# A change to a kernel

A Trainium2 kernel in raw Bass. Each change is traced through the code before it is run; then its result is given, and at the end why.

## The inputs

From the reference program:

~~~python
D_MODEL = 1024
BATCH = 1
SEQ = 256
DEPTH = 2
CHUNK = 64
N_A_LAYERS = DEPTH // 2
N_B_LAYERS = DEPTH - N_A_LAYERS
N_DENSE_LAYERS = (DEPTH + 1) // 2
N_MOE_LAYERS = DEPTH // 2
A_QK_DIM = 64
A_V_DIM = 2 * A_QK_DIM
A_HEADS = D_MODEL // (2 * A_QK_DIM)
A_QK_WIDTH = A_HEADS * 2 * A_QK_DIM
A_V_WIDTH = A_HEADS * A_V_DIM
B_HEAD_DIM = 64
B_Q_HEADS = D_MODEL // B_HEAD_DIM
B_KV_HEADS = 4
B_GROUP = B_Q_HEADS // B_KV_HEADS
WINDOW = 128
WINDOW_CHUNKS = WINDOW // CHUNK
BAND = WINDOW_CHUNKS * CHUNK
N_BUCKETS = 32
MAX_DISTANCE = 128
N_BIAS_HEADS = B_Q_HEADS
D_FF = 2816
N_EXPERTS = 8
TOP_K = 2
D_EXPERT = 3584
Q_BLOCK = 128
MOE_BLOCK = 256
ADA_SCALE = 0.5
EPS = 1e-6
NEG_INF = -1e30
kernel_name = "yoco_diffattn_swa_sink_moe_encoder"
_drawn_inputs = setup_inputs
def setup_inputs(seed: int = 0) -> dict:
    key = jax.random.key(seed)
    ks = iter(jax.random.split(key, 40))
    D = D_MODEL
    def w(shape, fan_in, scale=1.0):
        return jax.random.normal(next(ks), shape, jnp.float32) * (scale * fan_in ** -0.5)
    def gain(shape):
        return 1.0 + 0.05 * jax.random.normal(next(ks), shape, jnp.float32)
    def small(shape, s):
        return s * jax.random.normal(next(ks), shape, jnp.float32)
    return {
        "x": jax.random.normal(next(ks), (BATCH, SEQ, D), jnp.float32),
        "c": jax.random.normal(next(ks), (BATCH, D), jnp.float32),
        "ada_w": w((DEPTH, D, 6 * D), D, ADA_SCALE),
        "ada_b": small((DEPTH, 6 * D), 0.02),
        "norm_attn": gain((DEPTH, D)),
        "norm_ffn": gain((DEPTH, D)),
        "rel_bias": small((N_BUCKETS, N_BIAS_HEADS), 0.5),
        "a_w_qkv": w((N_A_LAYERS, D, 2 * A_QK_WIDTH + A_V_WIDTH), D),
        "a_q_norm": gain((N_A_LAYERS, A_QK_DIM)),
        "a_k_norm": gain((N_A_LAYERS, A_QK_DIM)),
        "a_lambda": small((N_A_LAYERS, 4, A_QK_DIM), 0.1),
        "a_subln": gain((N_A_LAYERS, A_V_DIM)),
        "a_w_o": w((N_A_LAYERS, A_V_WIDTH, D), A_V_WIDTH),
        "kv_ada_w": w((D, 2 * D), D, ADA_SCALE),
        "kv_ada_b": small((2 * D,), 0.02),
        "kv_norm": gain((D,)),
        "kv_w": w((D, 2 * B_KV_HEADS * B_HEAD_DIM), D),
        "kv_k_norm": gain((B_HEAD_DIM,)),
        "b_w_q": w((N_B_LAYERS, D, B_Q_HEADS * B_HEAD_DIM), D),
        "b_q_norm": gain((N_B_LAYERS, B_HEAD_DIM)),
        "b_sinks": small((N_B_LAYERS, B_Q_HEADS), 0.5),
        "b_w_o": w((N_B_LAYERS, B_Q_HEADS * B_HEAD_DIM, D), B_Q_HEADS * B_HEAD_DIM),
        "ffn_w_in": w((N_DENSE_LAYERS, D, 2 * D_FF), D),
        "ffn_w_out": w((N_DENSE_LAYERS, D_FF, D), D_FF),
        "moe_router_w": w((N_MOE_LAYERS, D, N_EXPERTS), D),
        "moe_router_b": small((N_MOE_LAYERS, N_EXPERTS), 0.01),
        "moe_w_in": w((N_MOE_LAYERS, N_EXPERTS, D, 2 * D_EXPERT), D),
        "moe_w_out": w((N_MOE_LAYERS, N_EXPERTS, D_EXPERT, D), D_EXPERT),
    }
def setup_inputs(seed=0):
    import zlib
    import numpy as np
    out = dict(_drawn_inputs(seed))
    spreads = {}
    factors = {'norm_attn': 3.619,
     'a_q_norm': 5.012,
     'a_k_norm': 6.124,
     'a_subln': 2.823,
     'kv_ada_b': 4.77,
     'kv_norm': 3.817,
     'kv_k_norm': 7.118,
     'b_q_norm': 8.0,
     'b_sinks': 8.0,
     'moe_router_b': 13.69}
    for name, (base, spread) in spreads.items():
        noise = np.random.default_rng([zlib.crc32(name.encode()), seed]).standard_normal(out[name].shape)
        drawn = base * np.exp(spread * noise) if base else spread * noise
        out[name] = __import__('jax').numpy.asarray(drawn.astype(out[name].dtype))
    for name, factor in factors.items():
        out[name] = (out[name] * factor).astype(out[name].dtype)
    return out
~~~

## The kernel

This version passes the check below. Parts that the changes do not touch are left out, as marked.

~~~python
import math
from contextlib import ExitStack
import concourse.bass as bass
import numpy as np
from concourse import mybir
ALU = mybir.AluOpType
ACT = mybir.ActivationFunctionType
AX = mybir.AxisListType.X
F32 = mybir.dt.float32
F32R = mybir.dt.float32r
I32 = mybir.dt.int32
P = 128
D = 1024
KT = D // P
TB = 2
# ... lines 16 to 24 left out
N_EXP = 8
D_EXP = 3584
EC = 512
E_STEPS = D_EXP // EC
# ... lines 29 to 42 left out
U_MOE = U_BO + KT
E_IN = KT
E_OUT = EC // P
E_UNITS = E_IN + E_OUT
MOE_STEPS = N_EXP * E_STEPS
U_END = U_MOE + MOE_STEPS * E_UNITS
MOD0 = (0, 1, 2, 3, 4, 6)
MOD1 = (0, 1, 2, 3, 4, 5)
# ... lines 51 to 55 left out
CST_IDENT, CST_TRI, CST_IOTA, CST_ONES, CST_LOWER = 0, 128, 256, 384, 512
CST_COLS = 512 + N_EXP * N_EXP
class Units:
    def __init__(self, first, turn=0, per_turn=0):
        assert per_turn % RAW_SLOTS == 0
        self.first, self.turn, self.per = first, turn, per_turn
    def raw(self, k):
        return (self.first + k) % RAW_SLOTS
    def split(self, k):
        return (self.first + k) % SPLIT_SLOTS
    def count(self, k):
        return self.turn * self.per + (self.first + k) if self.per else self.first + k
    def landed(self, k):
        n = 16 * ((self.first + k) // RAW_SLOTS + 1)
        return self.turn * (16 * self.per // RAW_SLOTS) + n if self.per else n
class Chain:
    def __init__(self, engine, sem):
        self.engine, self.sem, self.n, self.base = engine, sem, 0, None
    def __call__(self, instruction):
        instruction.then_inc(self.sem, 1)
        self.n += 1
        self.engine.wait_ge(self.sem, self.n if self.base is None else self.base + self.n)
def chunk_dynamic(turn):
    return not isinstance(turn, int)
def trunk(nc, t):
    ctx = ExitStack()
    with ctx:
        def sb(name, shape, dtype=F32):
            return ctx.enter_context(nc.sbuf_tensor(name, shape, dtype))
        def sem(name):
            return ctx.enter_context(nc.semaphore(name))
        WRAW = sb("WRAW", [P, RAW_SLOTS, UNIT])
        WHI = sb("WHI", [P, SPLIT_SLOTS, UNIT], F32R)
        WLO = sb("WLO", [P, SPLIT_SLOTS, UNIT], F32R)
        MOD = sb("MOD", [P, 9, D])
        SHR = sb("SHR", [P, 4 * D])
        X = sb("X", [P, TB, D])
        H = sb("H", [P, TB, D])
        HT_HI = sb("HT_HI", [P, KT, TB * P], F32R)
        HT_LO = sb("HT_LO", [P, KT, TB * P], F32R)
# ... lines 96 to 98 left out
        W4 = sb("W4", [P, D])
        S = sb("S", [P, 2, 2, 256])
        CST = sb("CST", [P, CST_COLS])
# ... lines 102 to 108 left out
        wr_lo = sb("wr_lo", [P, KT * N_EXP], F32R)
        rb = sb("rb", [P, N_EXP])
        ss = sb("ss", [P, TB, 16])
        nx = sb("nx", [P, TB, 2])
        sm = sb("sm", [P, S_BUFS, 16])
# ... lines 114 to 120 stand in the diff
        iota = CST[:, CST_IOTA:CST_IOTA + P]
        ones = CST[:, CST_ONES:CST_ONES + P]
        ADA = SHR[:, :].rearrange("p (s n) -> p s n", s=ADA_SLOTS)
# ... lines 124 to 139 left out
        FACT = Q[:, 0, 512:1024].rearrange("p (i f) -> p i f", i=TB)
        KBT = MOD[:, 7, :].rearrange("p (j k) -> p j k", j=4)
        KV = MOD[:, 8, :].rearrange("p (i n) -> p i n", i=TB)
# ... lines 143 to 156 stand in the diff
            return ap.bitcast(F32)
        w_landed = [sem(f"w_landed{r}") for r in range(RAW_SLOTS)]
# ... lines 159 to 161 left out
        w_used = sem("w_used")
# ... lines 163 to 168 left out
        cst_landed = sem("cst_landed")
# ... lines 170 to 187 left out
        h_ready = sem("h_ready")
# ... lines 189 to 215 left out
        r_shift = sem("r_shift")
        r_exp = sem("r_exp")
# ... lines 218 to 226 stand in the diff
        xt_ready = sem("xt_ready")
# ... lines 228 to 236 stand in the diff
        x_v = t["x"].rearrange("b (i p) d -> p (b i) d", p=P)
        out_v = t["out"].rearrange("b (i p) d -> p (b i) d", p=P)
        ffin_v = t["ffn_w_in"].rearrange("l (u k p) (c f) -> (l u) p k c f", k=2, p=P, c=2)
        ein_v = t["moe_w_in"].rearrange("l e (k p) (c j f) -> (l e) j k p c f", p=P, c=2, j=E_STEPS)
# ... lines 241 to 250 stand in the diff
            with nc.allow_non_contiguous_dma(reason="short rows of c"):
                sp.dma_start(condT[:, :], t["c"].rearrange("b (p k) -> p (b k)", p=P)).then_inc(c_landed, 16)
            sp.wait_ge(mod_clear, 1)
            sp.dma_start(MOD[0:1, 0:2, :], t["ada_b"][0:1, 0:2 * D].rearrange("o (c n) -> o c n", c=2)
                         ).then_inc(modb_first, 16)
            sp.dma_start(X[:, :, :], x_v).then_inc(x_landed, 16)
            sp.dma_start(CST[:, :], t["cst"]).then_inc(cst_landed, 16)
            sp.wait_ge(ada_used, 2 * KT - 1)
            def load(u, k, src, first_round=False, dst_shape=None):
                if not first_round:
                    sp.wait_ge(w_lo, u.count(k - RAW_SLOTS) + 1)
                dst = WRAW[:, u.raw(k), :]
                if dst_shape is not None:
                    dst = dst.rearrange(*dst_shape[0], **dst_shape[1])
                sp.dma_start(dst, src).then_inc(w_landed[u.raw(k)], 16)
# ... lines 266 to 273 left out
            def ff_load_in(u, k0, s):
                for k in range(FF_IN):
                    sp.wait_ge(w_lo, u.count(k0 + k - RAW_SLOTS) + 1)
                    r = u.raw(k0 + k)
                    for kt, landed in enumerate((w_landed[r], w_landed_b[r])):
                        sp.dma_start(WRAW[:, r, kt * 512:kt * 512 + 512].rearrange("p (c f) -> p c f", c=2),
                                     ffin_v[k][:, kt, :, bass.ds(s * FC, FC)]).then_inc(landed, 16)
# ... lines 281 to 305 left out
            def moe_loads(p):
                base = U_MOE + p * MOE_STEPS * E_UNITS
                e_load_in(Units(base), 0, 0, 0)
                base += E_IN
                with sp.Fori(0, N_EXP - 1) as e:
# ... lines 311 to 316 left out
                    e_load_out(u, E_IN, e * E_STEPS + (E_STEPS - 1))
                e = N_EXP - 1
                with sp.Fori(0, E_STEPS - 1) as j:
                    u = Units(base, e * E_STEPS + j, E_UNITS)
# ... lines 321 to 337 stand in the diff
                for k in range(KT):
                    n = chunk * KT + k
                    if not (first and k < ADA_SLOTS):
                        pool.wait_ge(ada_used, turn * KT + (n - ADA_SLOTS + 1) if chunk_dynamic(turn)
# ... lines 342 to 345 left out
            for rows in (MOD[:, 2:5, :], MOD[:, 6, :]):
                pool.memset(rows, 0.0).then_inc(mod_cleared, 1)
# ... lines 348 to 350 left out
            pool.dma_start(MOD[0:1, 6, :], t["ada_b"][0:1, 5 * D:6 * D]).then_inc(modb_landed, 16)
            for c in range(1, ADA_EARLY):
                ada_load(c, t["ada_w"][0], c * D)
            for j in range(TOEP_SLOTS):
                pool.wait_ge(toep_dram[j], 16 * (NBIAS // TOEP_SLOTS + (j < NBIAS % TOEP_SLOTS)))
            pool.wait_ge(ada_used, ADA_EARLY * KT)
            bias_src = bass.AP(TOEP, P - 1, [[SPAN - 1, P], [P * SPAN, NBIAS], [1, 2 * P]])
# ... lines 358 to 363 stand in the diff
            for rows in (MOD[:, 0:2, :], MOD[:, 5, :], MOD[:, 7:9, :]):
                pool.memset(rows, 0.0).then_inc(mod_cleared, 1)
            pool.wait_ge(h_ready, 3 * TB)
# ... lines 367 to 384 left out
            pool.memset(BIAS[0:64, :, 192:256], NEG).then_inc(bias_masked, 1)
            pool.memset(BIAS[0:64, :, 0:64], NEG).then_inc(bias_masked, 1)
# ... lines 387 to 406 stand in the diff
            def pair(b):
                return PS[:, b:b + 2, :].rearrange("p b n -> p (b n)")
            def hi(u, *units):
                for k in units:
                    act.wait_ge(w_landed[u.raw(k)], u.landed(k))
                    if u.first + k >= SPLIT_SLOTS:
                        act.wait_ge(w_used, u.count(k - SPLIT_SLOTS) + 1)
                    nc.scalar.activation(WHI[:, u.split(k), :], WRAW[:, u.raw(k), :], ACT.Copy
                                         ).then_inc(w_hi, 1)
            def hi_ff_in(u, units, turn, s0=False):
                first_step = [Units(U_FF).raw(k) for k in range(FF_IN)]
                for k in units:
                    r = u.raw(k)
                    act.wait_ge(w_landed_b[r], 16 if s0 else turn * 16 + (32 if r in first_step else 16))
# ... lines 421 to 437 left out
            def mod_rows(slot, bank, halves_before):
                act.wait_ge(mod_sum, halves_before + 2)
                nc.scalar.activation(MOD[:, slot, :], pair(bank), ACT.Copy).then_inc(mod_ready, 2)
            def ht_his(use, scale=None):
                for b in range(4):
                    act.wait_ge(ht_psum, 4 * use + b + 1)
                    nc.scalar.activation(
                        HT_HI[:, 2 * b:2 * b + 2, :].rearrange("p k s -> p (k s)"), PS[:, b, :], ACT.Copy,
                        **({} if scale is None else dict(scale=scale))).then_inc(ht_hi, 1)
            def transposed(first, dst_of, col, banks, total):
                for n, bank in enumerate(banks):
                    act.wait_ge(total, first + n + 1)
                    nc.scalar.activation(dst_of(n), PS[:, bank, :], ACT.Copy, scale=gcol[:, col:col + 1]
                                         ).then_inc(qkt_ready if total is qkt_psum else kbt_ready, 1)
# ... lines 452 to 495 left out
            small = [
# ... lines 497 to 567 left out
            def mod_half(slot, chunk, half):
                act.wait_ge(mod_sum, chunk * 2 + (2 * ADA_EARLY + 1 + half))
                row = MOD[:, bass.ds(slot, 1), half * 512:half * 512 + 512].rearrange("p o n -> p (o n)")
                nc.scalar.activation(row, PS[:, 3, :], ACT.Copy).then_inc(mod_ready, 1)
# ... lines 572 to 600 left out
            act.wait_ge(w_used, U_BQ)
# ... lines 602 to 609 left out
            act.wait_ge(w_used, U_BO)
# ... lines 611 to 616 left out
            nc.scalar.activation(wr_hi[:, :], wr[:, :], ACT.Copy).then_inc(wr_hi_ready, 1)
# ... lines 618 to 623 left out
            nc.scalar.activation(by_expert, PS[0:N_EXP, 4, 0:TB * P], ACT.Copy).then_inc(r_sbuf, 1)
            act.wait_ge(r_shift, 1)
            nc.scalar.activation(rt[:, 3, :], rt[:, 3, :], ACT.Exp).then_inc(r_exp, 1)
# ... lines 627 to 636 stand in the diff
                        act.wait_ge(w_used, last)
                    nc.scalar.activation(XT_HI.rearrange("p k s -> p (k s)"), pair(5), ACT.Copy
                                         ).then_inc(xt_hi, 1)
                def silu(u, k):
                    act.wait_ge(w_used, u.count(k) + 1)
                    nc.scalar.activation(ESIL, PS[:, 0, :], ACT.Silu).then_inc(e_silu, 1)
                def at(s):
                    act.wait_ge(e_at_psum, s + (steps0 + 1))
                    nc.scalar.activation(AT_HI[:, :], PS[:, 2, :], ACT.Copy).then_inc(e_at_hi, 1)
                def step(u, s):
                    hi(u, *range(0, 7))
# ... lines 648 to 656 stand in the diff
                base += E_IN
                silu(Units(base), -1)
                with act.Fori(0, N_EXP - 1) as e:
# ... lines 660 to 678 stand in the diff
        def _(dve):
            chain = Chain(dve, dve_chain)
            V_ = nc.vector
            def bc(ap, n):
                return ap.unsqueeze(2).broadcast_to([ap.shape[0], ap.shape[1], n])
            def lo(u, *units):
                for k in units:
                    dve.wait_ge(w_hi, u.count(k) + 1)
                    V_.tensor_tensor(WLO[:, u.split(k), :], WRAW[:, u.raw(k), :],
                                     f32(WHI[:, u.split(k), :]), ALU.subtract).then_inc(w_lo, 1)
            def products(n0, row, ks):
                for k in ks:
# ... lines 691 to 693 left out
                    V_.scalar_tensor_tensor(row, ADA[:, k % ADA_SLOTS, :], condT[:, k:k + 1], row,
                                            ALU.mult, ALU.add).then_inc(ada_used, 1)
# ... lines 696 to 705 left out
            def fold(scale_slot, scale, gains):
# ... lines 707 to 710 left out
                V_.scalar_tensor_tensor(MOD[:, scale_slot, :], scale, 1.0, GB,
                                        ALU.add, ALU.mult).then_inc(gain_used, 1)
            def norm(scale_slot, shift, gains):
                dve.wait_ge(gain_used, gains)
                for i in range(TB):
                    chain(V_.scalar_tensor_tensor(H[:, i, :], X[:, i, :], nx[:, i, 1:2], MOD[:, scale_slot, :],
                                                  ALU.mult, ALU.mult))
                    V_.tensor_tensor(H[:, i, :], H[:, i, :], shift, ALU.add
                                     ).then_inc(h_ready, 1)
            def ht_los(use, scale=None):
                for b in range(4):
                    dve.wait_ge(ht_hi, 4 * use + b + 1)
                    dst = HT_LO[:, 2 * b:2 * b + 2, :].rearrange("p k s -> p (k s)")
                    high = f32(HT_HI[:, 2 * b:2 * b + 2, :].rearrange("p k s -> p (k s)"))
                    if scale is None:
                        V_.tensor_tensor(dst, PS[:, b, :], high, ALU.subtract).then_inc(ht_lo, 1)
# ... lines 727 to 729 left out
            def head_norm(count, heads, width, src_of, dst_of, done, squares_wide=None):
                for i in range(TB):
                    dve.wait_ge(sq_ready, count + i + 1)
                    chain(V_.tensor_reduce(ss[:, i, 0:heads],
                                           W4[:, 0:heads * width].rearrange("p (h d) -> p h d", h=heads),
                                           axis=AX, op=ALU.add))
                    V_.tensor_scalar(ss[:, i, 0:heads], ss[:, i, 0:heads], 1.0 / width, EPS,
                                     ALU.mult, ALU.add).then_inc(var_ready, 1)
# ... lines 738 to 789 left out
            def pair(b):
                return PS[:, b:b + 2, :].rearrange("p b n -> p (b n)")
# ... lines 792 to 894 left out
            dve.wait_ge(w_used, U_KV)
# ... lines 896 to 918 left out
            dve.wait_ge(w_used, U_MOE)
# ... lines 920 to 922 left out
            norm(MOD1[4], MOD[:, MOD1[3], :], 5)
            ht_los(6)
            lo(u, 20, 21)
            def tok_e(n):
# ... lines 927 to 933 stand in the diff
            shape4 = [P, TB, N_EXP, N_EXP]
            above = W4[:, 0:128].rearrange("p (i e f) -> p i e f", i=TB, e=N_EXP)
            equal = W4[:, 128:256].rearrange("p (i e f) -> p i e f", i=TB, e=N_EXP)
            other, own = logits.unsqueeze(2).broadcast_to(shape4), logits.unsqueeze(3).broadcast_to(shape4)
            lower = CST[:, CST_LOWER:].rearrange("p (e f) -> p e f", e=N_EXP).unsqueeze(1).broadcast_to(shape4)
# ... lines 939 to 945 left out
            V_.tensor_tensor(ex, logits, bc(small[:, 0:2], N_EXP), ALU.subtract).then_inc(r_shift, 1)
# ... lines 947 to 951 left out
            chain(V_.tensor_tensor(wt, ex, bc(small[:, 4:6], N_EXP), ALU.mult))
            dve.wait_ge(pos_psum, 1)
            chain(V_.tensor_copy(rt[:, 5, :], PS[:, 6, 0:16]))
            chain(V_.tensor_reduce(small[0:1, 6:7], PS[0:1, 6, 16:24], axis=AX, op=ALU.max))
            V_.tensor_scalar(flag[:, :], small[0:1, 6:7], float(P), None, ALU.is_gt).then_inc(flag_ready, 1)
# ... lines 957 to 972 stand in the diff
                                     f32(XT_HI.rearrange("p k s -> p (k s)")), ALU.subtract).then_inc(xt_ready, 1)
                def act(s):
                    dve.wait_ge(e_silu, s + (steps0 + 1))
                    V_.tensor_tensor(EACT, ESIL, PS[:, 1, :], ALU.mult).then_inc(e_act, 1)
# ... lines 977 to 1028 stand in the diff
                return nc.tensor.matmul(out, a, b, start=start, stop=stop)
            def split_mm(out, a_hi, a_lo, w_hi_ap, w_lo_ap, start, stop):
                mm(out, a_hi, w_hi_ap, start, False)
                mm(out, a_hi, w_lo_ap, False, False)
                return mm(out, a_lo, w_hi_ap, False, stop)
            def split_ready(u, k):
                pe.wait_ge(w_lo, u.count(k) + 1)
            def project(u, k0, bank):
                for k in range(KT):
                    split_ready(u, k0 + k)
                    s = u.split(k0 + k)
                    for i in range(TB):
                        rows = slice(i * P, i * P + P)
# ... lines 1042 to 1045 left out
                    last.then_inc(w_used, 1)
            def ht_transposes(src, ready, counts):
                for i in range(TB):
                    pe.wait_ge(ready, counts[i])
                    for k in range(KT):
                        at = (k % 2) * 256 + i * P
# ... lines 1052 to 1062 left out
            def attention(a):
                sems = attn[a]
                def logits(n):
# ... lines 1066 to 1068 left out
                    for m in range(2):
                        rows = slice(m * 64, m * 64 + 64)
# ... lines 1071 to 1076 left out
                def transposes(n):
# ... lines 1078 to 1081 left out
                    for m in range(1 if a == "A" else 2):
                        for kt in range(i + 1):
                            at = m * 256 + kt * P
# ... lines 1085 to 1152 left out
            def f_in(u, k0, ks, first, last):
                for k in ks:
                    split_ready(u, k0 + k)
                    s = u.split(k0 + k)
                    for kt in range(2):
                        cols, kk = slice(kt * 512, kt * 512 + 512), 2 * k + kt
                        for i in range(TB):
                            rows = slice(i * P, i * P + P)
# ... lines 1161 to 1170 left out
            def f_out(u, k0, c, start, stop):
                split_ready(u, k0)
                s = u.split(k0)
                for i in range(TB):
                    rows = slice(c * 256 + i * P, c * 256 + i * P + P)
# ... lines 1176 to 1181 left out
            def mod_half(slot, chunk, half):
# ... lines 1183 to 1185 left out
                row = MOD[:, bass.ds(slot, 1), half * 512:half * 512 + 512].rearrange("p o n -> p (o n)")
# ... lines 1187 to 1221 left out
            for k in range(KT // 2):
                split_ready(u, k)
                s = u.split(k)
                for kt in range(2):
                    cols, kk = slice(kt * 512, kt * 512 + 512), 2 * k + kt
                    for i in range(TB):
                        rows = slice(i * P, i * P + P)
                        last = split_mm(PS[:, 4 + i, :], HT_HI[:, kk, rows], HT_LO[:, kk, rows], WHI[:, s, cols],
                                        WLO[:, s, cols], kk == 0, kk == KT - 1)
                last.then_inc(w_used, 1)
# ... lines 1232 to 1235 left out
            for b in range(2):
                for j in (2 * b, 2 * b + 1):
                    for i in range(TB):
                        at = (j % 2) * 256 + i * P
# ... lines 1240 to 1265 left out
            mm(PS[:, 6, 0:8], tri, m0)
            mm(PS[:, 6, 8:16], ones, m0, True, False)
            mm(PS[:, 6, 8:16], tri, m1, False, True)
            mm(PS[:, 6, 16:24], ones, m0, True, False)
# ... lines 1270 to 1285 stand in the diff
                        split_ready(u, k)
                        s = u.split(k)
# ... lines 1288 to 1296 left out
                        last.then_inc(w_used, 1)
# ... lines 1298 to 1302 left out
                def e_out(u, k0, s, start, stop):
                    pe.wait_ge(e_at, s + (steps0 + 1))
                    for c in range(4):
                        split_ready(u, k0 + c)
                        slot, rows = u.split(k0 + c), slice(c * P, (c + 1) * P)
                        for half in range(2):
                            cols = slice(half * 512, half * 512 + 512)
                            last = split_mm(PS[:, 3 + half, :], AT_HI[:, rows], AT_LO[:, rows],
# ... lines 1311 to 1349 stand in the diff
                    expert(e)
# ... lines 1351 to 1365 stand in the diff
        "a_lambda", "a_subln", "a_w_o", "kv_ada_w", "kv_ada_b", "kv_norm", "kv_w", "kv_k_norm", "b_w_q",
        "b_q_norm", "b_sinks", "b_w_o", "ffn_w_in", "ffn_w_out", "moe_router_w", "moe_router_b", "moe_w_in",
# ... lines 1368 to 1403 left out
~~~

## The check

Each version is built for the chip and then run in the instruction-level simulator with its race detector on. The run must end, and the outputs must be finite and agree with the reference within bounds. A version can fail by a data race, a semaphore race, a deadlock, NaN or inf, wrong values, a read of memory that it has not written, or a refusal by the build. The simulator fills memory that was never written with NaN and refuses most reads of bytes that still belong to an earlier tile.

## Change 1, to the kernel above

~~~diff
--- before.py
+++ after.py
@@ -114,7 +114,14 @@
         neglam = sb("neglam", [P, 4])
         rt = sb("rt", [P, 8, TB * N_EXP])
         flag = sb("flag", [1, 1], I32)
+        tokid = sb("tokid", [P, TB])
+        slot_tok = sb("slot_tok", [P, N_EXP], I32)
+        tok_row = sb("tok_row", [P, TB * 2], I32)
+        tok_w = sb("tok_w", [P, TB * 2])
+        pick = sb("pick", [P, 3, TB * N_EXP])
         PS = ctx.enter_context(nc.psum_tensor("PS", [P, 8, 512], F32))
+        H_ROWS = nc.dram_tensor("h_rows", (TB * P, D), F32)
+        Y_ROWS = nc.dram_tensor("y_rows", (N_EXP * TB * P, D), F32)
         TOEP = nc.dram_tensor("toep_rows", (NBIAS, P, SPAN), F32)
         ident = CST[:, CST_IDENT:CST_IDENT + P]
         tri = CST[:, CST_TRI:CST_TRI + P]
@@ -143,14 +150,11 @@
         KDUP = MOD[:, 6, :].rearrange("p (i j c d) -> p i j c d", i=TB, j=4, c=2)
         SEL = SHR[:, 0:2048].rearrange("p (e i s) -> p e i s", e=N_EXP, i=TB)
         by_expert = W4[0:N_EXP, 512:512 + TB * P]
-        XACC = MOD[:, 0:2, :]
         Y = MOD[:, 2, :]
         EACT = MOD[:, 3, 0:512]
         ESIL = MOD[:, 4, 0:512]
-        SELT_CUR = MOD[:, 6, 0:256]
-        OUT = MOD[:, 7:9, :]
-        SELW = OUT.rearrange("p a (e i s) -> p (a e) i s", i=TB, s=P)
-        SELW_CUR = MOD[:, 6, 256:512]
+        XG = MOD[:, 6, :]
+        PICKED = ((MOD[:, 0, :], MOD[:, 1, :]), (MOD[:, 7, :], MOD[:, 8, :]))
         XT_HI = HT_HI[:, 0:4, :].rearrange("p a (b s) -> p (a b) s", b=2)
         XT_LO = HT_LO[:, 0:4, :].rearrange("p a (b s) -> p (a b) s", b=2)
         def f32(ap):
@@ -218,9 +222,15 @@
         mask_ready = sem("mask_ready")
         pos_psum = sem("pos_psum")
         flag_ready = sem("flag_ready")
-        selw_ready = sem("selw_ready")
-        selw_cur = sem("selw_cur")
-        selt_psum = sem("selt_psum")
+        h_stored = sem("h_stored")
+        slots_psum = sem("slots_psum")
+        slots_ready = sem("slots_ready")
+        rows_ready = sem("rows_ready")
+        xg_landed = sem("xg_landed")
+        pos_next = sem("pos_next")
+        y_filled = sem("y_filled")
+        y_stored = sem("y_stored")
+        picked = [sem(f"picked{i}") for i in range(TB)]
         sel_ready = sem("sel_ready")
         g_psum = sem("g_psum")
         xt_hi = sem("xt_hi")
@@ -228,9 +238,6 @@
         e_silu, e_act = sem("e_silu"), sem("e_act")
         e_at_psum, e_at_hi, e_at = sem("e_at_psum"), sem("e_at_hi"), sem("e_at")
         ey_ready = sem("ey_ready")
-        selt_cur = sem("selt_cur")
-        sc_psum = sem("sc_psum")
-        sc_added = sem("sc_added")
         out_ready, out_stored = sem("out_ready"), sem("out_stored")
         dve_chain = sem("dve_chain")
         x_squares = sem("x_squares")
@@ -241,10 +248,9 @@
         eout_v = t["moe_w_out"].rearrange("l e (s p) d -> (l e s) p d", p=P)
         kvw_v = t["kv_w"].rearrange("(u k p) n -> u p k n", k=2, p=P)
         SMALL = 13
-        def overflow(engine):
+        def overflow_flag(engine):
             engine.wait_ge(flag_ready, 1)
-            over = engine.value_load(flag[0:1, 0:1], min_val=0, max_val=1)
-            return engine.If(over > 0)
+            return engine.value_load(flag[0:1, 0:1], min_val=0, max_val=1)
         block = ctx.enter_context(nc.Block())
         @block.sync
         def _(sp):
@@ -321,17 +327,15 @@
                     e_load_in(u, 0, e, j + 1)
                     e_load_out(u, E_IN, e * E_STEPS + j)
                 e_load_out(Units(base + (MOE_STEPS - 1) * E_UNITS), 0, MOE_STEPS - 1)
-            def store(p):
-                for b in range(TB):
-                    sp.wait_ge(out_ready, TB * p + b + 1)
-                    sp.dma_start(out_v[:, b, :], OUT[:, b, :]).then_inc(out_stored, 16)
-                sp.wait_ge(out_stored, 32 * (p + 1))
             moe_loads(0)
-            store(0)
-            with overflow(sp):
+            over = overflow_flag(sp)
+            with sp.If(over > 0):
                 moe_loads(1)
-                store(1)
                 sp.nop()
+            for b in range(TB):
+                sp.wait_ge(out_ready, b + 1)
+                sp.dma_start(out_v[:, b, :], PICKED[b][1]).then_inc(out_stored, 16)
+            sp.wait_ge(out_stored, 16 * TB)
         @block.gpsimd
         def _(pool):
             def ada_load(chunk, w, col, first=False, turn=0):
@@ -358,6 +362,11 @@
             pool.dma_start(BIAS, bias_src).then_inc(bias_landed, 16)
             pool.wait_ge(bias_landed, 16)
             pool.memset(BIAS[0:64, :, 192:256], NEG).then_inc(bias_masked, 1)
+            pool.wait_ge(cst_landed, 16)
+            for e in range(N_EXP):
+                row = (e * TB + 1) * P
+                pool.dma_start(Y_ROWS.ap()[row:row + P, :].rearrange("p (r n) -> p r n", r=2),
+                               CST[:, 0:512].unsqueeze(1).broadcast_to([P, 2, 512])).then_inc(y_filled, 16)
             pool.wait_ge(attn["A"]["pt_psum"], TB * HEADS)
             pool.dma_start(GB, t["norm_ffn"][0:1, :].partition_broadcast(P)).then_inc(gain_landed, 16)
             pool.wait_ge(h_ready, 2 * TB)
@@ -387,20 +396,34 @@
             pool.memset(BIAS[64:128, :, 0:128], NEG).then_inc(bias_masked, 1)
             pool.wait_ge(attn["B"]["pt_psum"], TB * HEADS)
             pool.dma_start(GB, t["norm_ffn"][1:2, :].partition_broadcast(P)).then_inc(gain_landed, 16)
-            def scatter_matrices(p):
-                pool.wait_ge(selw_ready, TB * N_EXP * p + TB)
-                if p:
-                    pool.wait_ge(selt_psum, N_EXP)
-                pool.tensor_copy(SELW_CUR, SELW[:, 0, :, :].rearrange("p i s -> p (i s)")).then_inc(selw_cur, 1)
-                with pool.Fori(1, N_EXP) as e:
-                    pool.wait_ge(selw_ready, e * TB + (TB * N_EXP * p + TB))
-                    pool.wait_ge(selt_psum, e + N_EXP * p)
-                    pool.tensor_copy(SELW_CUR, SELW[:, bass.ds(e, 1), :, :].rearrange("p o i s -> p (o i s)")
-                                     ).then_inc(selw_cur, 1)
-            scatter_matrices(0)
-            with overflow(pool):
-                scatter_matrices(1)
+            def gathered(dst, rows, index, landed):
+                pool.indirect_dma_start(dst, None, rows.ap(), bass.IndirectOffsetOnAxis(ap=index, axis=0)
+                                        ).then_inc(landed, 16)
+            def moe(p):
+                pool.wait_ge(slots_ready, p + 1)
+                gathered(XG, H_ROWS, slot_tok[:, 1:2], xg_landed)
+                for e in range(N_EXP):
+                    if e + 2 < N_EXP:
+                        pool.wait_ge(g_psum, N_EXP * p + e + 2)
+                        gathered(XG, H_ROWS, slot_tok[:, e + 2:e + 3], xg_landed)
+                    pool.wait_ge(ey_ready, N_EXP * p + e + 2)
+                    row = (e * TB + p) * P
+                    pool.dma_start(Y_ROWS.ap()[row:row + P, :], Y).then_inc(y_stored, 16)
+                    pool.wait_ge(y_stored, 16 * (N_EXP * p + e + 1))
+            for i in range(TB):
+                pool.wait_ge(h_ready, 5 * TB + i + 1)
+                pool.dma_start(H_ROWS.ap()[i * P:(i + 1) * P, :], H[:, i, :]).then_inc(h_stored, 16)
+            over = overflow_flag(pool)
+            pool.wait_ge(h_stored, 16 * TB)
+            pool.wait_ge(y_filled, 16 * N_EXP)
+            moe(0)
+            with pool.If(over > 0):
+                moe(1)
                 pool.nop()
+            pool.wait_ge(rows_ready, 1)
+            for i in range(TB):
+                for k in range(2):
+                    gathered(PICKED[i][k], Y_ROWS, tok_row[:, 2 * i + k:2 * i + k + 1], picked[i])
         @block.scalar
         def _(act):
             chain = Chain(act, x_squares)
@@ -627,10 +650,6 @@
             load_table(ACT.Silu)
             def moe(p):
                 steps0 = MOE_STEPS * p
-                def selt(e):
-                    act.wait_ge(selt_psum, e + (N_EXP * p + 1))
-                    act.wait_ge(sc_added, e * 4 + (4 * N_EXP * p + 1))
-                    nc.scalar.activation(SELT_CUR, PS[:, 7, 0:TB * P], ACT.Copy).then_inc(selt_cur, 1)
                 def xt(e, last=None):
                     act.wait_ge(g_psum, e + (N_EXP * p + 1))
                     if not isinstance(e, int):
@@ -648,9 +667,6 @@
                     at(s - 1)
                     hi(u, *range(7, 12))
                     silu(u, 7)
-                def y(e, last):
-                    act.wait_ge(w_used, last)
-                    nc.scalar.activation(Y, pair(3), ACT.Copy).then_inc(ey_ready, 1)
                 base = U_MOE + p * MOE_STEPS * E_UNITS
                 xt(0)
                 hi(Units(base), *range(0 if p else 6, 8))
@@ -660,19 +676,16 @@
                     with act.Fori(0, E_STEPS - 1) as j:
                         step(Units(base, e * E_STEPS + j, E_UNITS), e * E_STEPS + j + 1)
                     u = Units(base, e * E_STEPS + (E_STEPS - 1), E_UNITS)
-                    selt(e)
                     xt(e + 1, u.count(-E_OUT))
                     step(u, e * E_STEPS + E_STEPS)
-                    y(e, u.count(E_UNITS))
                 e = N_EXP - 1
                 with act.Fori(0, E_STEPS - 1) as j:
                     step(Units(base, e * E_STEPS + j, E_UNITS), j + (e * E_STEPS + 1))
-                selt(e)
                 at(MOE_STEPS - 1)
                 hi(Units(base + (MOE_STEPS - 1) * E_UNITS), *range(0, 4))
-                y(e, base + (MOE_STEPS - 1) * E_UNITS + E_OUT)
+            over = overflow_flag(act)
             moe(0)
-            with overflow(act):
+            with act.If(over > 0):
                 moe(1)
                 act.nop()
         @block.vector
@@ -927,7 +940,9 @@
                 return rt[:, n, :].rearrange("p (i e) -> p i e", i=TB)
             logits, rank, mask, ex, wt, pos = (tok_e(n) for n in range(6))
             small = rt[:, 6, :]
-            V_.memset(XACC, 0.0).then_inc(sc_added, 1)
+            chain(V_.tensor_tensor(W4[:, 256:384], ident, iota, ALU.mult))
+            chain(V_.tensor_reduce(tokid[:, 0:1], W4[:, 256:384], axis=AX, op=ALU.add))
+            V_.tensor_scalar(tokid[:, 1:2], tokid[:, 0:1], float(P), None, ALU.add).then_inc(ey_ready, 1)
             dve.wait_ge(r_logits, 1)
             chain(V_.tensor_tensor(logits, PS[:, 5, 0:16].rearrange("p (i e) -> p i e", i=TB),
                                    rb[:, :].unsqueeze(1).broadcast_to([P, TB, N_EXP]), ALU.add))
@@ -957,16 +972,44 @@
             def moe(p):
                 steps0 = MOE_STEPS * p
                 if p:
-                    chain(V_.tensor_scalar(rt[:, 5, :], rt[:, 5, :], -float(P), None, ALU.add))
+                    V_.tensor_scalar(rt[:, 5, :], rt[:, 5, :], -float(P), None, ALU.add).then_inc(pos_next, 1)
+                    dve.wait_ge(pos_next, 1)
                 for e in range(N_EXP):
                     for i in range(TB):
                         V_.tensor_scalar(SEL[:, e, i, :], iota, pos[:, i, e:e + 1], mask[:, i, e:e + 1],
                                          ALU.is_equal, ALU.mult).then_inc(sel_ready, 1)
-                def selw(*experts):
-                    for e in experts:
+                def rows():
+                    rank2, wt2, pos2 = rt[:, 1, :], rt[:, 4, :], rt[:, 5, :]
+                    at, chosen, part = pick[:, 0, :], pick[:, 1, :], pick[:, 2, :]
+                    at3 = at.rearrange("p (i e) -> p i e", i=TB)
+                    part3 = part.rearrange("p (i e) -> p i e", i=TB)
+                    first_row = iota[:, 0:N_EXP].unsqueeze(1).broadcast_to([P, TB, N_EXP])
+                    chain(V_.scalar_tensor_tensor(at3, first_row, float(TB * P), pos, ALU.mult, ALU.add))
+                    for k in range(2):
+                        chain(V_.tensor_scalar(chosen, rank2, float(k), None, ALU.is_equal))
+                        chain(V_.tensor_tensor(part, chosen, at, ALU.mult))
+                        chain(V_.tensor_reduce(small[:, 8 + 2 * k:10 + 2 * k], part3, axis=AX, op=ALU.add))
+                        chain(V_.tensor_tensor(part, chosen, wt2, ALU.mult))
+                        chain(V_.tensor_reduce(small[:, 12 + 2 * k:14 + 2 * k], part3, axis=AX, op=ALU.add))
                         for i in range(TB):
-                            V_.tensor_scalar(SELW[:, e, i, :], iota, pos[:, i, e:e + 1], wt[:, i, e:e + 1],
-                                             ALU.is_equal, ALU.mult).then_inc(selw_ready, 1)
+                            chain(V_.tensor_copy(tok_w[:, 2 * i + k:2 * i + k + 1],
+                                                 small[:, 12 + 2 * k + i:13 + 2 * k + i]))
+                    for k in range(2):
+                        for i in range(TB):
+                            last = V_.tensor_copy(tok_row[:, 2 * i + k:2 * i + k + 1],
+                                                  small[:, 8 + 2 * k + i:9 + 2 * k + i])
+                            if k and i:
+                                last.then_inc(rows_ready, 1)
+                            else:
+                                chain(last)
+                def slots():
+                    dve.wait_ge(slots_psum, p + 1)
+                    V_.tensor_copy(slot_tok[:, :], PS[:, 7, 0:N_EXP]).then_inc(slots_ready, 1)
+                def y(e, last):
+                    dve.wait_ge(w_used, last)
+                    if not isinstance(e, int) or e or p:
+                        dve.wait_ge(y_stored, e * 16 + 16 * N_EXP * p)
+                    V_.tensor_tensor(Y, pair(3), MOD[:, MOD1[5], :], ALU.mult).then_inc(ey_ready, 1)
                 def xt(e):
                     dve.wait_ge(xt_hi, e + (N_EXP * p + 1))
                     V_.tensor_tensor(XT_LO.rearrange("p k s -> p (k s)"), pair(5),
@@ -977,52 +1020,56 @@
                 def at_lo(s):
                     dve.wait_ge(e_at_hi, s + (steps0 + 1))
                     V_.tensor_tensor(AT_LO[:, :], PS[:, 2, :], f32(AT_HI[:, :]), ALU.subtract).then_inc(e_at, 1)
-                def step(u, s):
-                    lo(u, *range(0, 7))
+                def step(u, s, before=None):
+                    if before is not None:
+                        lo(u, *range(0, 5))
+                        y(before, u.count(0))
+                        lo(u, 5, 6)
+                    else:
+                        lo(u, *range(0, 7))
                     at_lo(s - 1)
                     lo(u, *range(7, 12))
                     act(s)
-                def scattered(e):
-                    for n in range(4):
-                        i, half = n // 2, n % 2
-                        dve.wait_ge(sc_psum, e * 4 + (4 * N_EXP * p + n + 1))
-                        dve.wait_ge(sc_added, e * 4 + (4 * N_EXP * p + n + 1))
-                        row = XACC[:, i, half * 512:half * 512 + 512]
-                        V_.tensor_tensor(row, row, PS[:, (7, 3, 4, 7)[n], :], ALU.add).then_inc(sc_added, 1)
+                def steps(e, before=None):
+                    turn = e * E_STEPS
+                    step(Units(base, turn, E_UNITS) if not isinstance(e, int) else Units(base + turn * E_UNITS),
+                         turn + 1, before)
+                    with dve.Fori(1, E_STEPS - 1) as j:
+                        step(Units(base, turn + j, E_UNITS), j + (turn + 1))
+                def turn_over(e):
+                    xt(e + 1)
+                    last = e * E_STEPS + (E_STEPS - 1)
+                    step(Units(base, last, E_UNITS) if not isinstance(e, int) else Units(base + last * E_UNITS),
+                         last + 1)
                 base = U_MOE + p * MOE_STEPS * E_UNITS
                 xt(0)
-                if p:
-                    dve.wait_ge(out_stored, 32)
-                selw(0, 1)
-                lo(Units(base), *range(0 if p else 6, 7))
-                selw(2, 3)
-                lo(Units(base), 7)
-                selw(4, 5)
+                slots()
+                lo(Units(base), *range(0 if p else 6, 8))
                 base += E_IN
                 act(0)
-                selw(6, 7)
-                with dve.Fori(0, N_EXP - 1) as e:
-                    with dve.Fori(0, E_STEPS - 1) as j:
-                        step(Units(base, e * E_STEPS + j, E_UNITS), e * E_STEPS + j + 1)
-                    xt(e + 1)
-                    step(Units(base, e * E_STEPS + (E_STEPS - 1), E_UNITS), e * E_STEPS + E_STEPS)
-                    scattered(e)
+                if not p:
+                    rows()
+                steps(0)
+                turn_over(0)
+                with dve.Fori(1, N_EXP - 1) as e:
+                    steps(e, e - 1)
+                    turn_over(e)
                 e = N_EXP - 1
-                with dve.Fori(0, E_STEPS - 1) as j:
-                    step(Units(base, e * E_STEPS + j, E_UNITS), j + (e * E_STEPS + 1))
+                steps(e, e - 1)
                 at_lo(MOE_STEPS - 1)
                 lo(Units(base + (MOE_STEPS - 1) * E_UNITS), *range(0, 4))
-                scattered(e)
-                dve.wait_ge(sc_added, 4 * N_EXP * (p + 1) + 1)
-                if p:
-                    dve.wait_ge(out_stored, 32)
-                for i in range(TB):
-                    chain(V_.tensor_tensor(OUT[:, i, :], XACC[:, i, :], MOD[:, MOD1[5], :], ALU.mult))
-                    V_.tensor_tensor(OUT[:, i, :], OUT[:, i, :], X[:, i, :], ALU.add).then_inc(out_ready, 1)
+                y(e, base + (MOE_STEPS - 1) * E_UNITS + E_OUT)
+            over = overflow_flag(dve)
             moe(0)
-            with overflow(dve):
+            with dve.If(over > 0):
                 moe(1)
                 dve.nop()
+            for i in range(TB):
+                dve.wait_ge(picked[i], 32)
+                chain(V_.scalar_tensor_tensor(PICKED[i][0], PICKED[i][0], tok_w[:, 2 * i:2 * i + 1], X[:, i, :],
+                                              ALU.mult, ALU.add))
+                V_.scalar_tensor_tensor(PICKED[i][1], PICKED[i][1], tok_w[:, 2 * i + 1:2 * i + 2], PICKED[i][0],
+                                        ALU.mult, ALU.add).then_inc(out_ready, 1)
         @block.tensor
         def _(pe):
             def mm(out, a, b, start=True, stop=True):
@@ -1270,16 +1317,24 @@
             mm(PS[:, 6, 16:24], ones, m1, False, True).then_inc(pos_psum, 1)
             def moe(p):
                 steps0 = MOE_STEPS * p
-                if p:
-                    pe.wait_ge(sc_added, 4 * N_EXP + 1)
                 pe.wait_ge(sel_ready, TB * N_EXP * p + TB)
-                def gather(e):
+                def gather_first():
                     for k in range(KT):
                         out = PS[:, 5 + k // 4, (k % 4) * P:(k % 4) * P + P]
                         for i in range(TB):
-                            sel = SEL[:, e, i, :] if isinstance(e, int) else SEL[
-                                :, bass.ds(e, 1), i, :].rearrange("p o s -> p (o s)")
-                            last = mm(out, H[:, i, k * P:(k + 1) * P], sel, i == 0, i == 1)
+                            last = mm(out, H[:, i, k * P:(k + 1) * P], SEL[:, 0, i, :], i == 0, i == 1)
+                    last.then_inc(g_psum, 1)
+                def slots():
+                    pe.wait_ge(sel_ready, TB * N_EXP * (p + 1))
+                    for e in range(N_EXP):
+                        for i in range(TB):
+                            last = mm(PS[:, 7, e:e + 1], SEL[:, e, i, :], tokid[:, i:i + 1], i == 0, i == 1)
+                    last.then_inc(slots_psum, 1)
+                def gather(e):
+                    pe.wait_ge(xg_landed, e * 16 + 16 * (N_EXP - 1) * p)
+                    for k in range(KT):
+                        last = nc.tensor.transpose(PS[:, 5 + k // 4, (k % 4) * P:(k % 4) * P + P],
+                                                   XG[:, k * P:(k + 1) * P], ident)
                     last.then_inc(g_psum, 1)
                 def e_in(u, ks):
                     for k in ks:
@@ -1311,39 +1366,26 @@
                                             WHI[:, slot, cols], WLO[:, slot, cols],
                                             start and c == 0, stop and c == 3)
                         last.then_inc(w_used, 1)
-                def step(u, s, start, stop):
+                def step(u, s, start, stop, e=None):
                     pe.wait_ge(e_act, s + steps0)
                     e_in(u, range(0, 4))
                     e_transposes(s - 1)
                     e_in(u, range(4, 8))
+                    if start:
+                        pe.wait_ge(ey_ready, e + (N_EXP * p + 1))
                     e_out(u, 8, s - 1, start, stop)
-                def scatter(e):
-                    pe.wait_ge(ey_ready, e + (N_EXP * p + 1))
-                    pe.wait_ge(selt_cur, e + (N_EXP * p + 1))
-                    for n in range(4):
-                        i, half = n // 2, n % 2
-                        if n == 3:
-                            pe.wait_ge(sc_added, e * 4 + (4 * N_EXP * p + 2))
-                        mm(PS[:, (7, 3, 4, 7)[n], :], SELT_CUR[:, i * P:(i + 1) * P],
-                           Y[:, half * 512:half * 512 + 512]).then_inc(sc_psum, 1)
                 base = U_MOE + p * MOE_STEPS * E_UNITS
-                gather(0)
+                gather_first()
+                slots()
                 pe.wait_ge(xt_ready, N_EXP * p + 1)
                 e_in(Units(base), range(0, 8))
                 base += E_IN
-                pe.wait_ge(sel_ready, TB * N_EXP * (p + 1))
                 def expert(e):
                     if not (isinstance(e, int) and e == N_EXP - 1):
                         gather(e + 1)
                     turn = e * E_STEPS
                     u = Units(base, turn, E_UNITS) if not isinstance(e, int) else Units(base + turn * E_UNITS)
-                    pe.wait_ge(sc_added, e * 4 + (4 * N_EXP * p + 1))
-                    pe.wait_ge(selw_cur, e + (N_EXP * p + 1))
-                    for i in range(TB):
-                        last = nc.tensor.transpose(PS[:, 7, i * P:(i + 1) * P], SELW_CUR[:, i * P:(i + 1) * P],
-                                                   ident)
-                    last.then_inc(selt_psum, 1)
-                    step(u, turn + 1, True, False)
+                    step(u, turn + 1, True, False, e)
                     with pe.Fori(1, E_STEPS - 1) as j:
                         step(Units(base, turn + j, E_UNITS), j + (turn + 1), False, False)
                 with pe.Fori(0, N_EXP - 1) as e:
@@ -1351,15 +1393,14 @@
                     pe.wait_ge(xt_ready, e + (N_EXP * p + 2))
                     u = Units(base, e * E_STEPS + (E_STEPS - 1), E_UNITS)
                     step(u, e * E_STEPS + E_STEPS, False, True)
-                    scatter(e)
                 e = N_EXP - 1
                 expert(e)
                 u = Units(base + (MOE_STEPS - 1) * E_UNITS)
                 e_transposes(MOE_STEPS - 1)
                 e_out(u, 0, MOE_STEPS - 1, False, True)
-                scatter(e)
+            over = overflow_flag(pe)
             moe(0)
-            with overflow(pe):
+            with pe.If(over > 0):
                 moe(1)
                 pe.nop()
 _INS = ["x", "c", "ada_w", "ada_b", "norm_attn", "norm_ffn", "rel_bias", "a_w_qkv", "a_q_norm", "a_k_norm",
~~~

### Trace

1. Hunks in order.
 - Buffers: adds `tokid`, `slot_tok` (I32), `tok_row` (I32), `tok_w`, `pick`, and DRAM `H_ROWS` (256 rows) and `Y_ROWS` (2048 rows).
 - Views: `XACC`, `SELT_CUR`, `OUT`, `SELW`, `SELW_CUR` go. `XG` is MOD slot 6, `PICKED` is slots 0, 1, 7, 8, and `Y` stays in slot 2.
 - Semaphores: scatter ones are replaced by `h_stored`, `slots_*`, `rows_ready`, `xg_landed`, `pos_next`, `y_filled`, `y_stored`, `picked`.
 - SP: one store after the If.
 - Pool: fills `Y_ROWS`, stores H, gathers XG, stores Y, gathers the picked rows.
 - ACT: loses `selt` and `y`.
 - DVE: `tokid`, `rows`, `slots`, `y`, split steps, final combine.
 - PE: `gather_first`, `slots` (bank 7), transposing `gather` (banks 5, 6), no scatter.

2. Space and columns. The new tiles cost 8+32+16+16+192 bytes per partition, which is small. `small` is `rt[:, 6, :]`, 16 columns; `rows` uses 8..11 for row numbers and 12..15 for weights, so it fits, above the 0..6 seen elsewhere.

3. Fill of `Y_ROWS`. For e=0 the row is 128, for e=7 it is 1920, ending at 2048. The source `CST[:, 0:512]` broadcast twice is 1024 values per partition, matching `(r n)`. `pool.wait_ge(cst_landed, 16)` needs SP's CST load, which SP issues before its `ada_used` wait. The fill is complete at `y_filled` 128, which Pool awaits before `moe(0)`, so the pass 1 stores to those rows are ordered after it.

4. H store: `pool.wait_ge(h_ready, 5 * TB + i + 1)`, values 11 and 12. Does `h_ready` reach 12? `norm` gives 2 per call and the last call passes gains 5, so five norms alone would give 10. Yet `ht_los(6)` shows seven transposed uses, so two are not norms, and `ht_transposes(src, ready, counts)` takes its semaphore as a parameter. One further group on `h_ready` makes the last norm 11 and 12. The deciding lines (792 to 918) are left out; printed lines neither prove nor refute the count.

5. `tokid`. `ident * iota` reduced gives p if iota starts at 0. CST's construction is left out, but `first_row` with factor 256, the overflow test `> P` and the `-P` shift agree with a zero base. The scratch `W4[:, 256:384]` is clear of `above`, `equal` and `by_expert`. The two chained steps order the reads on DVE. The last write raises `ey_ready` to 1, and PE reads `tokid` after `sel_ready` 16, raised by later instructions on the same strict FIFO engine.

6. Slots. PE writes `PS[:, 7, e:e+1]`, each pair starting and finishing before the next; the Trainium skill says `first_mm` clears written bits and not data, so finished columns stay. DVE reads after `slots_psum` p+1 and writes integers into `slot_tok`. An empty slot gives 0, a valid row, so the gathered content is finite and never selected later.

7. XG ring of one. Pool loads expert 1 first, then in trip e loads e+2 after `g_psum` 8p+e+2, which means gather(e+1) has read XG. Trip 0: `g_psum` 2, load 2. Trip 3: 5, load 5. Trip 5: 7, load 7. Seven loads per pass; gather(e) waits `e * 16 + 112 * p`: expert 1 is 16, expert 7 is 112, pass 1 expert 1 is 128. Only one load is in flight, so no partial counts mix. Pass 1's first load follows `slots_ready` 2, which follows PE's slots after gather(7), closing both XG and `slot_tok` reuse.

8. `ey_ready`. It starts at 1; y(e) of pass p makes it 8p+e+2. PE's wait before a starting `e_out` is e+8p+1: expert 0 needs 1, expert 3 needs 4 (y(2)), pass 1 expert 0 needs 9 (y(7)). That also protects banks 3 and 4 from overwriting. Pool's wait 8p+e+2 is the y it stores. Only DVE increments it.

9. Is y early? `y(before, u.count(0))` waits for every unit before the turn, whose last four are the previous expert's closing `e_out`. The last y waits base+55*12+4, the whole tail. During y PE touches banks 0, 1 and 2, while y reads 3 and 4. Overwriting Y waits `y_stored` 16e+128p: y(3) needs stores 0..2, pass 1's y(0) needs all eight. Stores are serial on Pool, so this count is exact.

10. Cycle search. In expert e, DVE does lo 0..4, then y(e-1), then lo 5, 6. PE needs only lo 0..3 for its first `e_in`, and y depends on the previous turn, whose lo, at_lo and act are already issued, and through `y_stored` on the stores of the experts before. gather(e+1) needs a load issued in Pool's trip e-1 before that trip waits on y(e-1). Pool's trip e-1 starts after y(e-2) is stored, one expert earlier. No loop closes.

11. Step counts on DVE. Expert 0: step 1, then j=1..5, then `turn_over` last=6, s=7. Expert 7: s=50..55, then `at_lo(55)`. The numbering is that of PE and ACT. `xt(e+1)` still precedes the last step.

12. Chain across the If. A chain call inside a skipped branch would leave n ahead of the semaphore. `pos_next` replaces the only one in pass 1, and `rows()` runs only under `if not p`; so the final chain counts stay right both ways. That closes.

13. Row choice. `at` = 256e+pos, computed before the `-P` shift; pass p stores at 256e+128p. Position 130 lands in pass 1, row 2. Rank 0 and 1 select one expert each, with `wt`. The gate is applied in y, X and the weights at the end: the same sum as before.

14. Tail. Each `picked[i]` has two gathers and a wait of 32, the total. They follow `rows_ready` and every `y_stored`; slots 7 and 8 held KBT and KV, whose readers precede the router. SP waits `out_ready` b+1. SEL's rewrite in pass 1 follows `slots_psum` 1, and bank 5, 6 reuse follows `xt_ready`.

15. Forecast. No fault is established. The riskiest new access is Pool's gather of `Y_ROWS` through `tok_row`, closed by `pool.wait_ge(y_stored, 16 * (N_EXP * p + e + 1))`, the `y_filled` wait and `rows_ready`. What remains is the unseen `h_ready` total; if that were short, a hang would come first. A pass is more likely.

Verdict before the run: it passes the check (chance of passing: 77 in 100).

### Result

The version passed the check. It also gave the right result on a Trainium2 chip.

## Why change 1 passed

A near version deadlocked:

~~~text
DeadlockException: Deadlock detected!
simulate(): machine quiescent with 8 timeline(s) still parked — deadlock:
  Core 0: DVE waits for an instruction of its own.
  The program has branches, so an instruction said to be still to come may never run.
  Core 0: DVE is stuck at I-5571 (TensorScalarPtr, kernel.py:1069): dve_chain (Sem232) is 198 and must be >= 199. DVE I-5573 (TensorScalarPtr, kernel.py:1067) would add 1, but comes 1 instruction after this wait, on the same engine.
[cut]
~~~

From that version to this one:

~~~diff
--- before.py
+++ after.py
@@ -228,4 +228,5 @@
         rows_ready = sem("rows_ready")
         xg_landed = sem("xg_landed")
+        pos_next = sem("pos_next")
         y_filled = sem("y_filled")
         y_stored = sem("y_stored")
@@ -972,5 +973,6 @@
                 steps0 = MOE_STEPS * p
                 if p:
-                    chain(V_.tensor_scalar(rt[:, 5, :], rt[:, 5, :], -float(P), None, ALU.add))
+                    V_.tensor_scalar(rt[:, 5, :], rt[:, 5, :], -float(P), None, ALU.add).then_inc(pos_next, 1)
+                    dve.wait_ge(pos_next, 1)
                 for e in range(N_EXP):
                     for i in range(TB):
~~~

The most fragile place is the DVE tail after `with dve.If(over > 0):`. `Chain` counts in Python: `self.n += 1` runs while the program is written, whether or not the branch later runs. This change puts `chain(V_.scalar_tensor_tensor(PICKED[i][0], ...` after the If, so its wait uses a count that must be the same on both paths.

The near version chained the `-float(P)` shift inside `moe(1)`. Its message says DVE is stuck with `dve_chain` at 198 where 199 is required. The simulated run evidently skipped the branch: the skipped shift never added its 1, while the tail's wait had counted it. The one increment still to come stands behind the wait on the same engine.

Here `.then_inc(pos_next, 1)` with `dve.wait_ge(pos_next, 1)` gives the shift its own semaphore, incremented and awaited only inside the branch. `if not p: rows()` keeps the other chained calls in pass 0. The rule comes from the `Chain` code, and the message confirms it.

The earlier kernel also chained the shift, but no DVE chain call followed its If; the output arithmetic was inside `moe(p)`. The taken branch is not shown by these messages.

The trace in hindsight. Step 12 decided it: it states that a chain call in a skipped branch leaves `n` ahead of the semaphore, and that `pos_next` avoids this. Step 15 nevertheless names the `Y_ROWS` gather as riskiest; the near run points to the chain count.

Step 9 is false in "During y PE touches banks 0, 1 and 2": `gather(e + 1)` also writes banks 5 and 6 there. Since `y` reads banks 3 and 4, its conclusion stands.

Step 4 rested on left-out lines for `h_ready`; the pass shows that it reaches 12. Step 5 left the base of `iota` to unprinted lines, and step 14 did so for the KBT and KV readers; the right result supports both. The other recounted numbers agree, among them 112, 128 and 9.

To carry over. When a change adds counted waits after a runtime branch, check that every counter advanced while writing the branch body also advances at run time when the branch is skipped. An increment confined to the branch, which nothing makes up when the branch is skipped, needs its own semaphore, or no wait after the branch whose fixed value counts it.
